# A change to a kernel

A Trainium2 kernel in raw Bass for eight cores. Each change is traced through the code before it is run; then its result is given, and at the end why.

## The inputs

From the reference program:

~~~python
D_MODEL = 2048
BATCH = 4
SEQ = 2048
DEPTH = 1
DEC_BATCH = 128
DEC_SEQ = 4
PAST_LEN = 16384
D_MIX = D_MODEL
D_POOL = D_MIX // 2
D_SSM = D_MIX - D_POOL
POOL_WINDOWS = (2, 4, 8, 16)
N_POOL_GROUPS = len(POOL_WINDOWS)
POOL_GROUP_DIM = D_POOL // N_POOL_GROUPS
POOL_BUF = max(POOL_WINDOWS) - 1
SSM_GROUP_CH = 16
N_SSM_GROUPS = D_SSM // SSM_GROUP_CH
SSM_STATE = 64
N_MEM = 256
N_XHEADS = 4
XHEAD_DIM = D_MODEL // N_XHEADS
D_FF = 5632
CONV_W = 3
CONV_BUF = CONV_W - 1
ALPHA = (2.0 * DEPTH) ** 0.25
BETA = (8.0 * DEPTH) ** -0.25
LN_EPS = 1e-5
~~~

The reference program's inputs, by name, type and shape, before any split over the cores:

~~~text
x_prompt: float32 [4, 2048, 2048]
x_sample: float32 [128, 4, 2048]
mem_prompt: float32 [4, 256, 2048]
state_pool: float32 [1, 128, 15, 1024]
state_ssm_re: float32 [1, 128, 64, 64]
state_ssm_im: float32 [1, 128, 64, 64]
state_conv: float32 [1, 128, 2, 5632]
cache_mem_k: float32 [1, 128, 256, 4, 512]
cache_mem_v: float32 [1, 128, 256, 4, 512]
w_in: float32 [1, 2048, 2048]
w_pool: float32 [1, 4, 256, 256]
pool_scale: float32 [1, 1024]
lambda_re: float32 [1, 64, 64]
lambda_im: float32 [1, 64, 64]
log_step: float32 [1, 64]
b_re: float32 [1, 64, 64, 16]
b_im: float32 [1, 64, 64, 16]
c_re: float32 [1, 64, 16, 64]
c_im: float32 [1, 64, 16, 64]
d_skip: float32 [1, 1024]
w_glu: float32 [1, 1024, 1024]
b_glu: float32 [1, 1024]
w_out: float32 [1, 2048, 2048]
ln1_g: float32 [1, 2048]
ln1_b: float32 [1, 2048]
w_q: float32 [1, 2048, 2048]
w_k: float32 [1, 2048, 2048]
w_v: float32 [1, 2048, 2048]
w_o: float32 [1, 2048, 2048]
ln2_g: float32 [1, 2048]
ln2_b: float32 [1, 2048]
w_gate: float32 [1, 2048, 5632]
w_up: float32 [1, 2048, 5632]
conv_w: float32 [1, 3, 5632]
conv_b: float32 [1, 5632]
w_down: float32 [1, 5632, 2048]
ln3_g: float32 [1, 2048]
ln3_b: float32 [1, 2048]
~~~

## The kernel

This version passes the check below. Parts that the changes do not touch are left out, as marked.

~~~python
import numpy as np
import contextlib
import concourse.bass as bass
import concourse.mybir as mybir
from concourse.bass_utils import run_bass_kernel_spmd
F32 = mybir.dt.float32
BF16 = mybir.dt.bfloat16
AF = mybir.ActivationFunctionType
ALU = mybir.AluOpType
AX = mybir.AxisListType
NCORES = 8
D = 2048
KC = 16
# ... lines 14 to 18 left out
FC = 44
# ... lines 20 to 22 left out
NOWN = 1024
NSMP = 64
NCOL = NOWN + 2 + NSMP
C_SMP = NOWN + 2
ALPHA = 2.0 ** 0.25
EPS = 1e-5
# ... lines 29 to 34 stand in the diff
MR = 81
ZR = MR + 1
NPW = 48
NGRP = 6
F0 = (0, 4, 12, 20, 28, 36, FC)
SCALE = float(HD) ** -0.5
POOL_M = (1, 3, 5)
# ... lines 42 to 44 left out
OFF_AT = 69760
OFF_UUP = 100352
OFF_BT = 104640
# ... lines 48 to 54 left out
OFF_LNT = 196896
OFF_MISC = 198656
OFF_PARAM = 211712
WS_SLOT = 8192
# ... lines 59 to 69 left out
    def up(self, name, key, by=1):
        s = self.sem(name)
        self.count[name] += by
        self.table[name, key] = self.count[name]
        return s, by
    def dma(self, name, key):
        return self.up(name, key, 16)
    def at(self, name, key):
        return self.sem(name), (1 if self.known is None else self.known[name, key])
# ... lines 79 to 86 left out
        self.bank, self.before, self.after, self.level, self.turn = [], [], [], {}, 0
    def new(self, bank=None, drains=1):
        if bank is None:
            bank, self.turn = self.turn % 6, self.turn + 1
        self.bank.append(bank)
        self.before.append(self.level.get(bank, 0))
        self.level[bank] = self.before[-1] + drains
        self.after.append(self.level[bank])
        return len(self.bank) - 1
def build_program(nc, sig, io):
    def din(name, shape):
        io["ins"][name] = nc.dram_tensor(name, list(shape), F32, kind="ExternalInput").ap()
        return io["ins"][name]
    def dout(name, shape):
        return nc.dram_tensor(name, list(shape), F32, kind="ExternalOutput").ap()
    def sb(name, shape, dt, off):
        nbytes = int(np.prod(shape[1:])) * (2 if dt == BF16 else 4)
        assert off % 32 == 0 and off + nbytes <= SB_END, (name, off, nbytes)
        return nc.alloc_sbuf_tensor_at(name, list(shape), dt, offset=SB_BASE + off).ap()
# ... lines 106 to 122 left out
    xr = din("xr", [128, KC, NCOL])
# ... lines 124 to 130 left out
    w_o = din("w_o", [8, 128, KC, 256])
    kTs = din("kTs", [16, 128, KC, NMEM])
    vs = din("vs", [16, 128, 2, D])
    w_gate = din("w_gate", [22, 128, KC, 256])
    w_up = din("w_up", [22, 128, KC, 256])
    w_down = din("w_down", [NGRP, 8, 128, 8, 256])
# ... lines 137 to 147 left out
    yT = dout("yT", [128, KC, NCOL])
# ... lines 149 to 201 left out
    SP = sb("SP", [128, 32, 2, K1], F32, 161792)
# ... lines 203 to 212 left out
    TMP = [sb("TMP%d" % par, [128, 2, 128], F32, o + 1024 * par) for par in range(2)]
# ... lines 214 to 219 stand in the diff
    LNT = [sb("LNT%d" % i, [128, NCOL], F32, OFF_LNT + i * 4384) for i in range(3)]
    ONES = sb("ONES", [128, 128], F32, OFF_PARAM)
    GB = [sb("GB%d" % i, [128, 2, KC], F32, OFF_PARAM + 512 + 128 * i) for i in range(3)]
    GBA = [sb("GBA%d" % i, [128, 2, KC], F32, OFF_LNT + 13152 + 128 * i) for i in range(2)]
    KT = sb("KT", [128, KC, NMEM], BF16, OFF_XT)
    VV = sb("VV", [128, 2, D], BF16, OFF_XT + 8192)
# ... lines 226 to 232 stand in the diff
    o = OFF_XT
    GE = [sb("GE%d" % i, [128, NCOL], F32, o + 4384 * i) for i in range(2)]; o += 8768
    CA = sb("CA", [128, C_SMP], F32, o); o += 4128
# ... lines 236 to 242 left out
    UE = [sb("UE%d" % i, [128, NCOL], BF16, OFF_XT + 20288 + 2208 * (i + 1)) for i in range(2)]
    ACTG = [sb("ACTG%d" % i, [128, 8, NCOL], BF16, OFF_BT + 17440 * i) for i in range(2)]
    tiles = Tiles()
# ... lines 246 to 273 left out
    t_z = {(m, hf): tiles.new(B_BF + hf, drains=1 + 2 * hf) for m in range(8) for hf in range(2)}
    t_glu = [[tiles.new() for _ in BLOCKS] for _ in range(8)]
    t_out, t_kv = [], {}
    for b in range(8):
# ... lines 278 to 286 stand in the diff
    t_q = [[tiles.new() for _ in BLOCKS] for _ in range(16)]
    att = [(128, 128 * t, h, None) for t in range(8) for h in range(NH)]
    att += [(2, 1024, h, None) for h in range(NH)] + [(4, None, h, q) for q in range(16) for h in range(NH)]
    NA = len(att)
    t_s, t_pt, t_o = {}, {}, {}
    for i in range(NA + 2):
        if i < NA:
            t_s[i] = tiles.new(drains=2)
        if 0 <= i - 1 < NA:
# ... lines 296 to 317 stand in the diff
        return PS[b] if b < 6 else PSBF[b - 6]
    def full(t):
        return sig.sem("tile_full"), t + 1
    def fill(t):
        assert sig.up("tile_full", t)[1] == 1 and sig.count["tile_full"] == t + 1, t
        return sig.sem("tile_full"), 1
    def free(t):
        return sig.sem("bank%d_drained" % tiles.bank[t]), before[t]
    def drain(t):
        return sig.up("bank%d_drained" % tiles.bank[t], t)
    def drained(t, n=None):
        v = tiles.after[t] if n is None else before[t] + n
# ... lines 330 to 340 stand in the diff
        w_free[key] = last_in.get(slot)
        last_in[slot] = last_tile
        w_view[key] = buf[:, 0:kcw * ncols].rearrange("p (k n) -> p k n", n=ncols)
# ... lines 344 to 348 left out
    for b in range(8):
        plan_load("main", j, ("out", b), KC, 256, t_out[2 * b + 1][2]); j += 1
        plan_load("main", j, ("k", b), KC, 256, t_kv["k", b]); j += 1
    for k in KV_REST:
# ... lines 353 to 372 stand in the diff
    sc_view = lambda v: v.rearrange("p s c -> p (s c)")
    smp_iq = lambda v: v.rearrange("p (i q) -> p q i", q=16)
    def pe_program(pe):
        for src, half, s8 in U_ORDER:
# ... lines 377 to 396 left out
        for src, i in TR_ORDER:
# ... lines 398 to 512 left out
        for m in range(8):
            for hf in range(2):
                t = t_z[m, hf]
                pe.wait_ge(*free(t))
                for jj in range(8):
                    ins = pe.transpose(out=bank(t)[:, jj * ZR:jj * ZR + MR],
# ... lines 519 to 533 stand in the diff
                            ins.then_inc(*fill(t))
# ... lines 535 to 538 left out
        def memory_block(kind, b):
            W, t = w_view[kind, b], t_kv[kind, b]
# ... lines 541 to 547 left out
            ins.then_inc(*fill(t))
        for b in range(8):
            linear("out", KC, 2 * b + 2, ABT, t_out, first=2 * b)
# ... lines 551 to 581 stand in the diff
        pe.wait_ge(*drained(t_q[15][2]))
        for i in range(NA + 2):
            if i < NA:
# ... lines 585 to 606 left out
            if 0 <= i - 2 < NA:
# ... lines 608 to 614 left out
                for dc in range(4):
                    for mt in range(2):
                        ins = pe.matmul(out=bank(t)[:, dc * 128:dc * 128 + n], lhsT=V[:, mt, (4 * h + dc) * 128:(4 * h + dc + 1) * 128],
# ... lines 618 to 631 stand in the diff
                    for t in grid:
                        pe.wait_ge(*free(t))
                    for kc in range(KC):
                        for t, (c0, c1) in zip(grid, BLOCKS):
                            ins = pe.matmul(out=bank(t)[:, 0:c1 - c0], lhsT=W[:, kc, (f % 2) * 128:(f % 2) * 128 + 128],
                                            rhs=AT[:, kc, c0:c1], start=(kc == 0), stop=(kc == KC - 1))
                            if kc == KC - 1:
                                ins.then_inc(*fill(t))
        def down(gi):
            nf = n_f(gi)
            pe.wait_ge(*sig.at("act_g", F0[gi + 1] - 1))
            for mo in range(16):
                W = w_view["d", gi, mo // 2]
# ... lines 645 to 648 left out
                for fl in range(nf):
                    for t, (c0, c1) in zip(t_dn[gi, mo], BLOCKS):
                        ins = pe.matmul(out=bank(t)[:, 0:c1 - c0], lhsT=W[:, fl, (mo % 2) * 128:(mo % 2) * 128 + 128],
# ... lines 652 to 663 stand in the diff
        return eng.tensor_copy(out=out, in_=src)
    def tr_copies(eng, me):
        eng.wait_ge(*sig.at("table_step", "last_y"))
        for n, (src, i) in enumerate(TR_ORDER):
# ... lines 668 to 677 left out
    def act_program(act):
# ... lines 679 to 686 left out
        for src, half, s8 in U_ORDER:
# ... lines 688 to 757 left out
        for mo in range(8):
            for t, (c0, c1) in zip(t_glu[mo], BLOCKS):
                act.wait_ge(*full(t))
                if n >= 2:
                    act.wait_ge(*sig.at("glu_mul", n - 2))
# ... lines 763 to 797 stand in the diff
            act.wait_ge(*full(t))
            act.activation(out=STG[kind, b], in_=v, func=AF.Copy).then_inc(*drain(t))
# ... lines 800 to 816 stand in the diff
        for i in range(NA + 2):
            if i < NA:
# ... lines 819 to 838 left out
        for f in range(FC):
            ta, tb, tc = t_g[f]
            ge, ue = GE[f % 2], UE[f % 2]
            act.wait_ge(*full(ta))
            if f >= 2:
                act.wait_ge(*sig.at("conv_t", (f - 2, "w0")))
# ... lines 845 to 856 stand in the diff
            act.wait_ge(*drained(tc))
            act.activation(out=SCV[:, f, :, :], in_=GS[:, :, 4:6], func=AF.Copy).then_inc(*sig.up("scv_done", f))
# ... lines 859 to 865 left out
            if f >= 1:
                act.wait_ge(*sig.at("act_g", f - 1))
            act.activation(out=SL[:, 0:C_SMP], in_=CA, func=AF.Silu).then_inc(*sig.up("silu", (f, 0)))
# ... lines 869 to 875 stand in the diff
            k = key or step_n[0]
# ... lines 877 to 879 left out
        tt = lambda out, a, b, op: dve.tensor_tensor(out=out, in0=a, in1=b, op=op)
# ... lines 881 to 906 left out
        step(dve.reciprocal(out=sm["den"], in_=sm["den"]))
# ... lines 908 to 1006 left out
        def t_mats(q):
            for par in range(2):
# ... lines 1009 to 1015 left out
                for gi in range(2):
                    g = 2 * (2 * q + gi) + par
                    ins = dve.scalar_tensor_tensor(out=TDO[q % 2][par][:, gi, 0:128], in0=IDB, scalar=DSK[:, g:g + 1],
# ... lines 1019 to 1038 left out
        for mo in range(8):
            for t, (c0, c1) in zip(t_glu[mo], BLOCKS):
                dve.wait_ge(*drained(t))
                if n == 0:
                    dve.wait_ge(*drained(t_z[7, 0]))
                    dve.wait_ge(*drained(t_z[7, 1]))
# ... lines 1045 to 1093 stand in the diff
                t, S_ = t_s[i], SM[i % 4]
                dve.wait_ge(*full(t))
                dve.reduce_max(out=S_[0:n, 0:1], in_=bank(t)[0:n, 0:NMEM], axis=AX.X).then_inc(*drain(t))
# ... lines 1097 to 1102 left out
            if 0 <= i - 1 < NA:
# ... lines 1104 to 1106 left out
                if i - 1 >= 4:
# ... lines 1108 to 1115 stand in the diff
        def conv(gi):
            for f in range(F0[gi], F0[gi + 1]):
                tc = t_g[f][2]
                ge, ue = GE[f % 2], UE[f % 2]
                dve.wait_ge(*full(tc))
                dve.wait_ge(*drained(tc, 1))
                if f >= 1:
                    dve.wait_ge(*sig.at("conv_as", f - 1))
                if f == 0:
                    dve.wait_ge(*sig.at("conv_hist", 0))
                dve.tensor_copy(out=GS[:, :, 0:2], in_=SCV[:, f, :, :])
                dve.tensor_copy(out=GS[:, :, 2:6], in_=smp_iq(bank(tc)[:, 298:362])).then_inc(*drain(tc))
                if f >= 2:
                    dve.wait_ge(*sig.at("act_g", f - 2))
                for t, (c0, c1) in list(zip(t_up[f], BLOCKS))[1:]:
                    dve.wait_ge(*full(t))
                    dve.tensor_copy(out=ue[:, c0:c1], in_=bank(t)[:, 0:c1 - c0]).then_inc(*drain(t))
                w0, w1 = CW[:, f, 0:1], CW[:, f, 1:2]
                dve.wait_ge(*sig.at("conv_a", f))
                dve.wait_ge(*sig.at("ge_halo", f))
                pair = lambda v, a, n: v[:, a:a + 2 * n].rearrange("p (s k) -> p s k", k=n)
                stt(CA[:, 64:896], ge[:, 0:832], w1, CA[:, 64:896])
                stt(CA[:, 0:64], ge[:, 961:1025], w1, CA[:, 0:64])
                ca_end = pair(CA, 896, 65)[:, :, 1:65]
                stt(ca_end, pair(ge, 832, 65)[:, :, 0:64], w1, ca_end).then_inc(*sig.up("conv_t", (f, "w1")))
                dve.wait_ge(*sig.at("conv_t", (f, "w1")))
                stt(CA[:, 128:896], ge[:, 0:768], w0, CA[:, 128:896])
                ca_two = pair(CA, 0, 64)
                stt(ca_two, pair(ge, 896, 65)[:, :, 0:64], w0, ca_two)
                stt(ca_end, pair(ge, 768, 64), w0, ca_end).then_inc(*sig.up("conv_t", (f, "w0")))
                dve.wait_ge(*sig.at("conv_as", f))
                dve.wait_ge(*drained(tc))
                stt(AS, GS[:, :, 1:5], w1, AS).then_inc(*sig.up("conv_t", (f, "s1")))
                dve.wait_ge(*sig.at("conv_t", (f, "s1")))
                stt(AS, GS[:, :, 0:4], w0, AS).then_inc(*sig.up("conv_t", (f, "s0")))
                dve.wait_ge(*sig.at("silu", (f, 1)))
                dve.wait_ge(*drained(t_up[f][0]))
                dve.wait_ge(*drained(t_up[f][2]))
# ... lines 1154 to 1159 stand in the diff
                    dve.wait_ge(*full(t))
# ... lines 1161 to 1180 stand in the diff
        for st in range(m // 2 + 1):
# ... lines 1182 to 1201 left out
        tt = lambda out, a, b, op: eng.tensor_tensor(out=out, in0=a, in1=b, op=op)
        own = SBF[:, ri, gs, 1:65].rearrange("p g (b k) -> p g b k", k=16)
        loc = SP[:, gs, ri, 64:128].rearrange("p g (b k) -> p g b k", k=16)
        last, x1, x2 = SP[:, gs, ri, 62], C[0][:, :, 0, 0], C[1][:, :, 0, 0]
# ... lines 1206 to 1219 left out
        eng.tensor_copy(out=own[:, :, :, 0], in_=HB[:, 4:8, ri, gs].rearrange("p b g -> p g b"))
        tt(own[:, :, :, 1:16], C[0], loc[:, :, :, 0:15], ALU.add).then_inc(*sig.up(name, gr))
    def pool_program(pool):
        def load(key, src):
            if w_free[key] is not None:
                pool.wait_ge(*full(w_free[key]))
            pool.dma_start(out=w_view[key], in_=src, max_dma_last_dim=8192).then_inc(*sig.dma(w_slot[key], key))
        tt = lambda out, a, b, op: pool.tensor_tensor(out=out, in0=a, in1=b, op=op)
# ... lines 1228 to 1296 left out
        def hstep(ins, key=None):
# ... lines 1298 to 1330 left out
        for k in range(4):
            load(*order[k])
            if k == 0:
                pool.dma_start(out=MT, in_=memT, max_dma_last_dim=8192).then_inc(*sig.dma("mem", 0))
        for i in range(2):
# ... lines 1336 to 1355 stand in the diff
            load(("q", b), w_q[b])
# ... lines 1357 to 1390 stand in the diff
        sp.dma_start(out=MV, in_=mvals).then_inc(*sig.dma("mv", 0))
        for n in ("bre", "bim", "cre", "cim"):
            sp.dma_start(out=sm[n], in_=ssm_in[n]).then_inc(*sig.dma("ld_" + n, 0))
        sp.dma_start(out=ONES, in_=ones_d).then_inc(*sig.dma("ones", 0))
        sp.dma_start(out=DSK, in_=dskT).then_inc(*sig.dma("dsk", 0))
        sp.dma_start(out=PSC, in_=pscale).then_inc(*sig.dma("psc", 0))
        sp.dma_start(out=BG, in_=b_glu).then_inc(*sig.dma("bglu", 0))
# ... lines 1398 to 1403 left out
        sp.dma_start(out=INVC, in_=invc).then_inc(*sig.dma("invc", 0))
        sp.wait_ge(*full(t_tr["o", 7]))
        sp.dma_start(out=PH, in_=poolT).then_inc(*sig.dma("hist", 0))
        sp.wait_ge(*sig.at("es_rolled", 7))
        sp.dma_start(out=s_pool, in_=PH).then_inc(*sig.dma("spool", 0))
        sp.wait_ge(*sig.at("pps", 7))
        sp.dma_start(out=p_pool, in_=PPS).then_inc(*sig.dma("ppool", 0))
        sp.wait_ge(*sig.at("pt_done", 7))
        sp.dma_start(out=H0, in_=h0_d).then_inc(*sig.dma("h0", 0))
        sp.wait_ge(*sig.at("hb", (1, 8)))
        sp.dma_start(out=p_ssm, in_=HB[:, 8, :, :]).then_inc(*sig.dma("p_ssm", 0))
        sp.wait_ge(*sig.at("h0_step", "out"))
        sp.dma_start(out=s_ssm, in_=H0).then_inc(*sig.dma("s_ssm", 0))
# ... lines 1417 to 1419 left out
        for kind, b in [("k", b) for b in range(8)] + KV_REST:
# ... lines 1421 to 1425 left out
        sp.dma_start(out=CW, in_=convw).then_inc(*sig.dma("cw", 0))
        sp.dma_start(out=FL, in_=flag).then_inc(*sig.dma("fl", 0))
        sp.dma_start(out=SCV, in_=convT).then_inc(*sig.dma("conv_hist", 0))
        sp.wait_ge(*sig.at("pcv_done", FC - 1))
# ... lines 1430 to 1438 stand in the diff
        @block.tensor
        def _(e):
            pe_program(e)
        @block.scalar
        def _(e):
# ... lines 1444 to 1478 left out
    sp = inp["state_pool"][0, 16 * c:16 * c + 16]
# ... lines 1480 to 1534 left out
    xr = _cols(own, xs, halo)
# ... lines 1536 to 1560 left out
    sh["w_gate"] = _tile_w(inp["w_gate"][0], 256)
    sh["w_up"] = _tile_w(inp["w_up"][0], 256)
    wd = inp["w_down"][0].reshape(FC, 128, 8, 256)
    wdp = np.zeros((NGRP, 8, 128, 8, 256), np.float32)
    for gi in range(NGRP):
# ... lines 1566 to 1581 left out
        sig = Signals(nc, stack, known)
# ... lines 1583 to 1586 left out
        _, _, counts = build_once(None)
        nc, ins, _ = build_once(counts)
# ... lines 1589 to 1592 left out
    nc, ins = build()
# ... lines 1594 to 1619 left out
        yT = o["yT"].transpose(1, 0, 2).reshape(D, NCOL)
# ... lines 1621 to 1638 left out
~~~

## The check

Each version is built for the chip and then run in the instruction-level simulator with its race detector on. The run must end, and the outputs must be finite and agree with the reference within bounds. A version can fail by a data race, a semaphore race, a deadlock, NaN or inf, wrong values, a read of memory that it has not written, or a refusal by the build. The simulator fills memory that was never written with NaN and refuses most reads of bytes that still belong to an earlier tile. The race detector takes semaphore waits and drains, with what follows from them, as order. Queue order serves between TensorE's matmuls and transposes, except in the row-tile case below; on another engine it does not order a compute instruction's write after an earlier compute instruction's read, whatever the distance. It also counts as data races, when nothing orders them, two engines on one PSUM bank and 32-partition quadrant, reads included; two matmuls from different row tiles of one tiling mode into one bank and quadrant; and two Pool instructions in which different Q7 cores both read or both write the same 16 partitions, the cores being counted from each operand's start partition. A wait on an engine's compute instruction covers its earlier compute instructions. Most reads of SBUF or PSUM bytes last written under another tensor's name are refused, padding included.

## Change 1, to the kernel above

~~~diff
--- before.py
+++ after.py
@@ -29,6 +29,7 @@
 BLOCKS = ((0, 364), (364, 728), (728, NCOL))
 SB_BASE = 16640
 SB_END = 212736
+PARTS = (((0, 3),), ((0, 2), (2, 3)), ((0, 2), (2, 3)))
 TWO_PI_LO = 6.283185
 MAGIC = 12582912.0
 K1 = 144
@@ -214,6 +215,8 @@
     Z2 = sb("Z2", [MR, 8, 16, 8, CH], BF16, 161792)
     ZT = sb("ZT", [128, 8, NCOL], BF16, OFF_AT)
     WS = [sb("ws%d" % i, [128, WS_SLOT // 2], BF16, OFF_WS + i * WS_SLOT) for i in range(4)]
+    WBT = [sb("wbt%d" % i, [128, WS_SLOT // 2], BF16, OFF_BT + i * WS_SLOT) for i in range(4)]
+    WAT = [sb("wat%d" % i, [128, WS_SLOT // 2], BF16, OFF_AT + i * WS_SLOT) for i in range(4)]
     RT = sb("RT", [128, KC, NCOL], F32, OFF_RT)
     AT = sb("AT", [128, KC, NCOL], BF16, OFF_AT)
     BT = sb("BTt", [128, KC, NCOL], BF16, OFF_BT)
@@ -226,7 +229,7 @@
     MT = sb("MT", [128, KC, NMEM], BF16, OFF_MT)
     STG = {}
     for i in range(16):
-        STG["kv"[i // 8], i % 8] = sb("STG%d" % i, [128, 2, 256], F32, OFF_AT + 2048 * i if i < 8 else OFF_BT + 2048 * (i - 8))
+        STG["kv"[i // 8], i % 8] = sb("STG%d" % i, [128, 2, 256], F32, OFF_AT + 2048 * i if i < 8 else OFF_BT + 18496 + 2048 * (i - 8))
     QT, OT = BT, AT
     PB = [sb("PB%d" % i, [128, 2, 256], BF16, OFF_LNT + 1024 * i) for i in range(4)]
     SM = [sb("SM%d" % i, [128, 8], F32, OFF_LNT + 4096 + 32 * i) for i in range(4)]
@@ -278,9 +281,13 @@
         t_out += [[tiles.new() for _ in BLOCKS] for _ in range(2)]
         t_kv["k", b] = tiles.new(drains=2)
     t_ln = {}
-    def plan_ln(i):
-        t_ln[i] = ([tiles.new(drains=2) for _ in BLOCKS], [tiles.new() for _ in BLOCKS])
-    plan_ln(0)
+    def cols(i, p):
+        b0, b1 = PARTS[i][p]
+        return BLOCKS[b0][0], BLOCKS[b1 - 1][1]
+    def plan_ln(i, p):
+        b0, b1 = PARTS[i][p]
+        t_ln[i, p] = ([tiles.new(drains=2) for _ in range(b0, b1)], [tiles.new() for _ in range(b0, b1)])
+    plan_ln(0, 0)
     KV_REST = [("v", b) for b in range(8)]
     for k in KV_REST:
         t_kv[k] = tiles.new(drains=2)
@@ -296,22 +303,38 @@
             t_pt[i - 1] = tiles.new(B_BF + (i - 1) % 2)
         if 0 <= i - 2 < NA:
             t_o[i - 2] = tiles.new()
-    t_wo = [[tiles.new() for _ in BLOCKS] for _ in range(16)]
-    plan_ln(1)
+    def plan_parts(i, grid):
+        for p, (b0, b1) in enumerate(PARTS[i]):
+            for mo in range(16):
+                for b in range(b0, b1):
+                    grid[mo][b] = tiles.new()
+                if p == 1 and mo == 1:
+                    plan_ln(i, 0)
+        plan_ln(i, 1)
+    t_wo = [[None] * 3 for _ in range(16)]
+    plan_parts(1, t_wo)
     t_g, t_up, t_dn = {}, {}, {}
     def n_f(gi):
         return F0[gi + 1] - F0[gi]
-    def plan_gu(gi):
-        for f in range(F0[gi], F0[gi + 1]):
+    def plan_gu(fs):
+        for f in fs:
             t_g[f] = (tiles.new(), tiles.new(), tiles.new(drains=2))
             t_up[f] = [tiles.new() for _ in BLOCKS]
-    plan_gu(0)
-    for gi in range(NGRP):
-        if gi + 1 < NGRP:
-            plan_gu(gi + 1)
+    t_g[0], t_up[0], t_g[1] = [None] * 3, [None] * 3, [None] * 3
+    FIRST = ((t_g[0], "g", 0), (t_up[0], "u", 0), (t_g[1], "g", 1))
+    for b0, b1 in PARTS[1]:
+        for grid, kind, f in FIRST:
+            for b in range(b0, b1):
+                grid[b] = tiles.new(drains=2 if kind == "g" and b == 2 else 1)
+    t_up[1] = [tiles.new() for _ in BLOCKS]
+    plan_gu(range(2, F0[1]))
+    for gi in range(NGRP - 2):
+        plan_gu(range(F0[gi + 1], F0[gi + 2]))
         for mo in range(16):
             t_dn[gi, mo] = [tiles.new() for _ in BLOCKS]
-    plan_ln(2)
+    plan_gu(range(F0[NGRP - 1], FC))
+    t_last = [[None] * 3 for _ in range(16)]
+    plan_parts(2, t_last)
     before = tiles.before
     def bank(t):
         b = tiles.bank[t]
@@ -330,11 +353,15 @@
         return sig.sem("bank%d_drained" % tiles.bank[t]), v
     w_slot, w_free, w_view, last_in = {}, {}, {}, {}
     def plan_load(ring, i, key, kcw, ncols, last_tile):
-        slot = {"main": i % 4, "gu": i % 3, "dn": "3" + "ab"[i % 2], "ip": "p%d" % (i % 2)}[ring]
+        slot = {"main": i % 4, "gu": i % 3, "dn": "3" + "ab"[i % 2], "ip": "p%d" % (i % 2), "bt": "bt%d" % i, "last": "l%d" % i}[ring]
         if ring == "dn":
             buf = WS[3][:, 2048 * (i % 2):2048 * (i % 2) + 2048]
         elif ring == "ip":
             buf = WIP[i % 2].rearrange("p k n -> p (k n)")
+        elif ring == "bt":
+            buf = WBT[i - 4]
+        elif ring == "last":
+            buf = (WS[i // 2] if i < 8 else WAT[i // 2 - 4])[:, 2048 * (i % 2):2048 * (i % 2) + 2048]
         else:
             buf = WS[slot]
         w_slot[key] = "ws%s_loaded" % slot
@@ -353,20 +380,30 @@
         plan_load("main", j, k, KC, 256, t_kv[k]); j += 1
     for b in range(8):
         plan_load("main", j, ("q", b), KC, 256, t_q[2 * b + 1][2]); j += 1
+    for b in range(4, 8):
+        last_in["bt%d" % b] = t_s[NA - 1]
     for q in range(16):
         i_last = 36 + 4 * q + 3
         plan_load("main", j, ("sk", q), KC, NMEM, t_s[i_last]); j += 1
         plan_load("main", j, ("sv", q), 2, D, t_o[i_last]); j += 1
     for b in range(8):
-        plan_load("main", j, ("wo", b), KC, 256, t_wo[2 * b + 1][2]); j += 1
+        if b < 4:
+            plan_load("main", j, ("wo", b), KC, 256, t_wo[2 * b + 1][2]); j += 1
+        else:
+            plan_load("bt", b, ("wo", b), KC, 256, t_wo[2 * b + 1][2])
     last_in["3a"] = last_in["3b"] = last_in[3]
     for b in range(22):
         plan_load("gu", 2 * b, ("g", b), KC, 256, t_g[2 * b + 1][2])
         plan_load("gu", 2 * b + 1, ("u", b), KC, 256, t_up[2 * b + 1][2])
     j = 0
-    for gi in range(NGRP):
+    for gi in range(NGRP - 2):
         for nb in range(8):
             plan_load("dn", j, ("d", gi, nb), n_f(gi), 256, t_dn[gi, 2 * nb + 1][2]); j += 1
+    for nb in range(8):
+        for k in range(2):
+            n = (6, 4, 0, 2, 8, 10, 12, 14)[nb] + k
+            last_in["l%d" % n] = last_in["3" + "ab"[k]] if n >= 6 and n < 8 else last_in[n // 2] if n < 6 else t_up[FC - 1][2]
+            plan_load("last", n, ("d", NGRP - 2 + k, nb), 8, 256, t_last[2 * nb + 1][2])
     def w_ready(key):
         return sig.at(w_slot[key], key)
     bc = lambda v, n: v.unsqueeze(2).to_broadcast([128, 32, n])
@@ -519,15 +556,15 @@
                                        in_=Z2[:, m, 8 * hf + jj, :, :].rearrange("p g c -> p (g c)"),
                                        identity=IDB[0:MR, 0:MR])
                 ins.then_inc(*fill(t))
-        def linear(kind, kcw, nout, src, grid, per=2, first=0):
+        def linear(kind, kcw, nout, src, grid, per=2, first=0, blocks=(0, 3)):
             for mo in range(first, nout):
                 W = w_view[kind, mo // per]
                 if mo % per == 0:
                     pe.wait_ge(*w_ready((kind, mo // per)))
-                for t in grid[mo]:
+                for t in grid[mo][blocks[0]:blocks[1]]:
                     pe.wait_ge(*free(t))
                 for kc in range(kcw):
-                    for t, (c0, c1) in zip(grid[mo], BLOCKS):
+                    for t, (c0, c1) in list(zip(grid[mo], BLOCKS))[blocks[0]:blocks[1]]:
                         ins = pe.matmul(out=bank(t)[:, 0:c1 - c0], lhsT=W[:, kc, (mo % per) * 128:(mo % per) * 128 + 128],
                                         rhs=src[:, kc, c0:c1], start=(kc == 0), stop=(kc == kcw - 1))
                         if kc == kcw - 1:
@@ -551,31 +588,32 @@
             if b == 0:
                 pe.wait_ge(*sig.at("mem", 0))
             memory_block("k", b)
-        def ln_sums(i):
+        def ln_sums(i, p):
             if i == 0:
                 pe.wait_ge(*sig.at("ones", 0))
             for k, name in ((0, "ln_s1"), (1, "ln_s2")):
-                pe.wait_ge(*sig.at(name, (i, 15)))
-                for t, (c0, c1) in zip(t_ln[i][k], BLOCKS):
+                pe.wait_ge(*sig.at(name, (i, p, 15)))
+                for t, (c0, c1) in zip(t_ln[i, p][k], BLOCKS[slice(*PARTS[i][p])]):
                     pe.wait_ge(*free(t))
                     pe.matmul(out=bank(t)[:, 0:c1 - c0], lhsT=ONES, rhs=LNT[k][:, c0:c1], start=True, stop=True).then_inc(*fill(t))
-        def first_two(pairs, i):
+        def first_few(pairs, i, p):
+            blocks = slice(*PARTS[i][p])
             for _, grid in pairs:
-                for t in grid:
+                for t in grid[blocks]:
                     pe.wait_ge(*free(t))
             for kc in range(KC):
-                pe.wait_ge(*sig.at("ln_out", (i, kc)))
+                pe.wait_ge(*sig.at("ln_out", (i, p, kc)))
                 for lw, grid in pairs:
-                    for t, (c0, c1) in zip(grid, BLOCKS):
+                    for t, (c0, c1) in zip(grid[blocks], BLOCKS[blocks]):
                         ins = pe.matmul(out=bank(t)[:, 0:c1 - c0], lhsT=lw[:, kc, :], rhs=AT[:, kc, c0:c1],
                                         start=(kc == 0), stop=(kc == KC - 1))
                         if kc == KC - 1:
                             ins.then_inc(*fill(t))
-        ln_sums(0)
+        ln_sums(0, 0)
         for kind, b in KV_REST:
             memory_block(kind, b)
         pe.wait_ge(*w_ready(("q", 0)))
-        first_two([(w_view["q", 0][:, :, 128 * k:128 * k + 128], t_q[k]) for k in range(2)], 0)
+        first_few([(w_view["q", 0][:, :, 128 * k:128 * k + 128], t_q[k]) for k in range(2)], 0, 0)
         linear("q", KC, 16, AT, t_q, first=2)
         pe.wait_ge(*drained(t_q[15][0]))
         pe.wait_ge(*drained(t_q[15][1]))
@@ -618,14 +656,19 @@
                                         rhs=PB[(i - 2) % 4][:, 1, mt * 128:mt * 128 + n], start=(mt == 0), stop=(mt == 1))
                 ins.then_inc(*fill(t))
         pe.wait_ge(*drained(t_o[NA - 1]))
-        linear("wo", KC, 16, OT, t_wo)
-        ln_sums(1)
+        linear("wo", KC, 16, OT, t_wo, blocks=PARTS[1][0])
+        linear("wo", KC, 2, OT, t_wo, blocks=PARTS[1][1])
+        ln_sums(1, 0)
+        linear("wo", KC, 16, OT, t_wo, first=2, blocks=PARTS[1][1])
+        ln_sums(1, 1)
         pe.wait_ge(*w_ready(("g", 0)))
         pe.wait_ge(*w_ready(("u", 0)))
-        first_two([(w_view["g", 0][:, :, 0:128], t_g[0]), (w_view["u", 0][:, :, 0:128], t_up[0])], 1)
+        first_chunks = [(w_view[kind, 0][:, :, 128 * f:128 * f + 128], grid) for grid, kind, f in FIRST]
+        first_few(first_chunks, 1, 0)
+        first_few(first_chunks, 1, 1)
         def gate_up(gi):
             for f in range(max(F0[gi], 1), F0[gi + 1]):
-                for kind, grid in (("g", t_g[f]), ("u", t_up[f])):
+                for kind, grid in (("g", t_g[f]), ("u", t_up[f]))[1 if f == 1 else 0:]:
                     W = w_view[kind, f // 2]
                     if f % 2 == 0:
                         pe.wait_ge(*w_ready((kind, f // 2)))
@@ -652,12 +695,37 @@
                                         rhs=ACTG[gi % 2][:, fl, c0:c1], start=(fl == 0), stop=(fl == nf - 1))
                         if fl == nf - 1:
                             ins.then_inc(*fill(t))
+        def down_last(mos, p):
+            blocks = slice(*PARTS[2][p])
+            for mo in mos:
+                for t in t_last[mo][blocks]:
+                    pe.wait_ge(*free(t))
+            for k in range(2):
+                gi = NGRP - 2 + k
+                pe.wait_ge(*sig.at("act_g", F0[gi + 1] - 1))
+                for mo in mos:
+                    W = w_view["d", gi, mo // 2]
+                    pe.wait_ge(*w_ready(("d", gi, mo // 2)))
+                    for fl in range(8):
+                        for t, (c0, c1) in zip(t_last[mo][blocks], BLOCKS[blocks]):
+                            ins = pe.matmul(out=bank(t)[:, 0:c1 - c0], lhsT=W[:, fl, (mo % 2) * 128:(mo % 2) * 128 + 128],
+                                            rhs=ACTG[gi % 2][:, fl, c0:c1], start=(k == 0 and fl == 0), stop=(k == 1 and fl == 7))
+                            if k == 1 and fl == 7:
+                                ins.then_inc(*fill(t))
         gate_up(0)
-        for gi in range(NGRP):
-            if gi + 1 < NGRP:
-                gate_up(gi + 1)
+        for gi in range(NGRP - 2):
+            gate_up(gi + 1)
             down(gi)
-        ln_sums(2)
+        gate_up(NGRP - 1)
+        down_last((0, 1, 2), 0)
+        for mo in range(3, 16):
+            down_last((mo,), 0)
+        for mo in range(2):
+            down_last((mo,), 1)
+        ln_sums(2, 0)
+        for mo in range(2, 16):
+            down_last((mo,), 1)
+        ln_sums(2, 1)
     def evacuate(eng, is_act, out, src):
         if is_act:
             return eng.activation(out=out, in_=src, func=AF.Copy)
@@ -763,35 +831,45 @@
                 act.activation(out=SG[n % 2][:, 0:c1 - c0], in_=bank(t)[:, 0:c1 - c0], func=AF.Sigmoid,
                                bias=BG[:, mo:mo + 1]).then_inc(*drain(t))
                 n += 1
-        def square(i, grid, mo):
-            act.wait_ge(*drained(grid[mo][2]))
+        def square(i, p, grid, mo):
+            c0, c1 = cols(i, p)
+            act.wait_ge(*drained(grid[mo][PARTS[i][p][1] - 1]))
             if mo >= 1:
-                act.wait_ge(*sig.at("ln_s2", (i, mo - 1)))
-            act.activation(out=LNT[2], in_=RT[:, mo, :], func=AF.Square).then_inc(*sig.up("ln_sq", (i, mo)))
-        def means(i):
-            s1 = t_ln[i][0]
-            for b, (c0, c1) in enumerate(BLOCKS):
+                act.wait_ge(*sig.at("ln_s2", (i, p, mo - 1)))
+            act.activation(out=LNT[2][:, c0:c1], in_=RT[:, mo, c0:c1], func=AF.Square).then_inc(*sig.up("ln_sq", (i, p, mo)))
+        def means(i, p):
+            s1 = t_ln[i, p][0]
+            blocks = BLOCKS[slice(*PARTS[i][p])]
+            for b, (c0, c1) in enumerate(blocks):
                 p1 = bank(s1[b])[:, 0:c1 - c0]
                 act.wait_ge(*full(s1[b]))
                 act.activation(out=LNT[0][:, c0:c1], in_=p1, func=AF.Copy, scale=1.0 / D).then_inc(*drain(s1[b]))
                 if b == 0:
-                    act.wait_ge(*sig.at("ln_s2", (i, 15)))
+                    act.wait_ge(*sig.at("ln_s2", (i, p, 15)))
                 act.activation(out=LNT[2][:, c0:c1], in_=p1, func=AF.Square, scale=1.0 / D).then_inc(*drain(s1[b]))
-            for b, (c0, c1) in enumerate(BLOCKS):
-                act.wait_ge(*sig.at("ln_var", (i, b)))
-                act.activation(out=LNT[2][:, c0:c1], in_=LNT[1][:, c0:c1], func=AF.Sqrt).then_inc(*sig.up("ln_std", (i, b)))
+            for b, (c0, c1) in enumerate(blocks):
+                act.wait_ge(*sig.at("ln_var", (i, p, b)))
+                act.activation(out=LNT[2][:, c0:c1], in_=LNT[1][:, c0:c1], func=AF.Sqrt).then_inc(*sig.up("ln_std", (i, p, b)))
             act.wait_ge(*sig.at("gb%d" % i, 1))
-        def gains(i, kc):
-            act.wait_ge(*sig.at("ln_norm_v", (i, kc)))
-            out = AT[:, kc, :] if i < 2 else RT[:, kc, :]
-            act.activation(out=out, in_=RT[:, kc, :], func=AF.Identity, scale=GB[i][:, 0, kc:kc + 1],
-                           bias=GB[i][:, 1, kc:kc + 1]).then_inc(*sig.up("ln_out", (i, kc)))
+        def gains(i, p, kc):
+            c0, c1 = cols(i, p)
+            act.wait_ge(*sig.at("ln_norm", (i, p, kc)))
+            out = AT[:, kc, c0:c1] if i < 2 else RT[:, kc, c0:c1]
+            act.activation(out=out, in_=RT[:, kc, c0:c1], func=AF.Identity, scale=GB[i][:, 0, kc:kc + 1],
+                           bias=GB[i][:, 1, kc:kc + 1]).then_inc(*sig.up("ln_out", (i, p, kc)))
         def layer_norm(i, grid):
             for mo in range(16):
-                square(i, grid, mo)
-            means(i)
+                square(i, 0, grid, mo)
+            square(i, 1, grid, 0)
+            square(i, 1, grid, 1)
+            means(i, 0)
             for kc in range(KC):
-                gains(i, kc)
+                gains(i, 0, kc)
+                if kc + 2 < 16:
+                    square(i, 1, grid, kc + 2)
+            means(i, 1)
+            for kc in range(KC):
+                gains(i, 1, kc)
         def memory_out(kind, b):
             t = t_kv[kind, b]
             v = bank(t).rearrange("p (t c) -> p t c", t=2)
@@ -800,17 +878,18 @@
             out = KT[:, 2 * b:2 * b + 2, :] if kind == "k" else VV[:, :, 256 * b:256 * b + 256]
             act.activation(out=out, in_=v, func=AF.Copy).then_inc(*drain(t))
         for mo in range(16):
-            square(0, t_out, mo)
+            square(0, 0, t_out, mo)
             if mo % 2:
                 memory_out("k", mo // 2)
-        means(0)
+        means(0, 0)
         act.wait_ge(*sig.at("st_first", 7))
         for kc in range(KC):
-            gains(0, kc)
+            gains(0, 0, kc)
             if kc < len(KV_REST):
                 memory_out(*KV_REST[kc])
-        act.wait_ge(*sig.at("st_rest", ("v", 7)))
         for mo in range(16):
+            if mo == 8:
+                act.wait_ge(*sig.at("st_rest", ("v", 7)))
             for t, (c0, c1) in zip(t_q[mo], BLOCKS):
                 act.wait_ge(*full(t))
                 act.activation(out=QT[:, mo, c0:c1], in_=bank(t)[:, 0:c1 - c0], func=AF.Copy, scale=SCALE).then_inc(*drain(t))
@@ -845,12 +924,15 @@
             act.activation(out=ge[:, 0:364], in_=bank(ta)[:, 0:364], func=AF.Copy).then_inc(*drain(ta))
             act.wait_ge(*full(tb))
             act.activation(out=ge[:, 364:728], in_=bank(tb)[:, 0:364], func=AF.Copy).then_inc(*drain(tb))
-            act.wait_ge(*full(tc))
-            act.activation(out=ge[:, 728:C_SMP], in_=bank(tc)[:, 0:C_SMP - 728], func=AF.Copy).then_inc(*drain(tc))
-            act.wait_ge(*full(t_up[f][0]))
-            if f >= 2:
-                act.wait_ge(*sig.at("act_g", f - 2))
-            act.activation(out=ue[:, 0:364], in_=bank(t_up[f][0])[:, 0:364], func=AF.Copy).then_inc(*drain(t_up[f][0]))
+            for what in (("up", "last") if f == 0 else ("last", "up")):
+                if what == "last":
+                    act.wait_ge(*full(tc))
+                    act.activation(out=ge[:, 728:C_SMP], in_=bank(tc)[:, 0:C_SMP - 728], func=AF.Copy).then_inc(*drain(tc))
+                else:
+                    act.wait_ge(*full(t_up[f][0]))
+                    if f >= 2:
+                        act.wait_ge(*sig.at("act_g", f - 2))
+                    act.activation(out=ue[:, 0:364], in_=bank(t_up[f][0])[:, 0:364], func=AF.Copy).then_inc(*drain(t_up[f][0]))
             act.wait_ge(*drained(tc, 1))
             act.activation(out=ge[:, 896:C_SMP:65], in_=ge[:, 896:C_SMP:65], func=AF.Copy, scale=FL[:, 0:1]).then_inc(*sig.up("ge_halo", f))
             act.activation(out=PCV[:, f, :], in_=ge[:, 960:C_SMP:65], func=AF.Copy).then_inc(*sig.up("pcv_done", f))
@@ -869,7 +951,7 @@
             act.wait_ge(*sig.at("conv_t", (f, "s0")))
             act.activation(out=SL[:, C_SMP:NCOL].rearrange("p (i q) -> p q i", q=16), in_=AS,
                            func=AF.Silu).then_inc(*sig.up("silu", (f, 1)))
-        layer_norm(2, [t_dn[NGRP - 1, mo] for mo in range(16)])
+        layer_norm(2, t_last)
     def dve_program(dve):
         step_n = [0]
         def step(ins, key=None):
@@ -1045,49 +1127,85 @@
                 ins = tt(ABT[:, 8 + mo, c0:c1], SG[n % 2][:, 0:c1 - c0], ZT[:, mo, c0:c1], ALU.mult)
                 ins.then_inc(*sig.up("glu_mul", n))
                 n += 1
-        def residual(i, grid):
-            for mo in range(16):
-                if i == 0 and mo % 4 == 0:
-                    dve.wait_ge(*sig.at("xr%d" % (mo // 4), 0))
-                for b, (t, (c0, c1)) in enumerate(zip(grid[mo], BLOCKS)):
-                    dve.wait_ge(*full(t))
-                    x = RT[:, mo, c0:c1]
-                    if i == 0:
-                        dve.scalar_tensor_tensor(out=x, in0=x, scalar=ALPHA, in1=bank(t)[:, 0:c1 - c0], op0=ALU.mult,
-                                                 op1=ALU.add).then_inc(*drain(t))
-                    else:
-                        dve.wait_ge(*(sig.at("ln_scaled", (0, mo)) if i == 1 else drained(t_dn[NGRP - 2, mo][2])))
-                        tt(x, x, bank(t)[:, 0:c1 - c0], ALU.add).then_inc(*drain(t))
-                square_sum(i, mo)
-        def square_sum(i, mo):
-            dve.wait_ge(*sig.at("ln_sq", (i, mo)))
+        def residual(i, p, grid, mo):
+            if i == 0 and mo % 4 == 0:
+                dve.wait_ge(*sig.at("xr%d" % (mo // 4), 0))
+            if mo == 15:
+                square_sum(i, p, 14)
+            for b in range(*PARTS[i][p]):
+                t, (c0, c1) = grid[mo][b], BLOCKS[b]
+                dve.wait_ge(*full(t))
+                x = RT[:, mo, c0:c1]
+                if i == 0:
+                    dve.scalar_tensor_tensor(out=x, in0=x, scalar=ALPHA, in1=bank(t)[:, 0:c1 - c0], op0=ALU.mult,
+                                             op1=ALU.add).then_inc(*drain(t))
+                else:
+                    dve.wait_ge(*(sig.at("ln_scaled", (0, mo)) if i == 1 else drained(t_dn[NGRP - 3, mo][2])))
+                    tt(x, x, bank(t)[:, 0:c1 - c0], ALU.add).then_inc(*drain(t))
+            if mo == 15:
+                square_sum(i, p, 15)
+            elif mo:
+                square_sum(i, p, mo - 1)
+        def square_sum(i, p, mo):
+            c0, c1 = cols(i, p)
+            s, x = LNT[1][:, c0:c1], LNT[2][:, c0:c1]
+            dve.wait_ge(*sig.at("ln_sq", (i, p, mo)))
             if mo:
-                dve.wait_ge(*sig.at("ln_s2", (i, mo - 1)))
-                tt(LNT[1], LNT[1], LNT[2], ALU.add).then_inc(*sig.up("ln_s2", (i, mo)))
+                dve.wait_ge(*sig.at("ln_s2", (i, p, mo - 1)))
+                tt(s, s, x, ALU.add).then_inc(*sig.up("ln_s2", (i, p, mo)))
             else:
-                dve.tensor_copy(out=LNT[1], in_=LNT[2]).then_inc(*sig.up("ln_s2", (i, mo)))
-        def layer_norm(i):
-            s1, s2 = t_ln[i]
-            for b, (c0, c1) in enumerate(BLOCKS):
+                dve.tensor_copy(out=s, in_=x).then_inc(*sig.up("ln_s2", (i, p, mo)))
+        def deviations(i, p):
+            s1, s2 = t_ln[i, p]
+            blocks = BLOCKS[slice(*PARTS[i][p])]
+            for b, (c0, c1) in enumerate(blocks):
                 var = LNT[1][:, c0:c1]
                 dve.wait_ge(*full(s2[b]))
                 dve.wait_ge(*drained(s1[b]))
                 dve.scalar_tensor_tensor(out=var, in0=bank(s2[b])[:, 0:c1 - c0], scalar=1.0 / D, in1=LNT[2][:, c0:c1],
                                          op0=ALU.mult, op1=ALU.subtract).then_inc(*drain(s2[b]))
                 dve.wait_ge(*drained(s2[b]))
-                dve.tensor_scalar(out=var, in0=var, scalar1=EPS, scalar2=None, op0=ALU.add).then_inc(*sig.up("ln_var", (i, b)))
-            for b, (c0, c1) in enumerate(BLOCKS):
-                dve.wait_ge(*sig.at("ln_std", (i, b)))
-                dve.reciprocal(out=LNT[1][:, c0:c1], in_=LNT[2][:, c0:c1]).then_inc(*sig.up("ln_rstd", (i, b)))
-            normalize(dve, "v", i, list(range(KC)))
-            if i < 2:
-                dve.wait_ge(*sig.at("gba", 0))
-                for kc in range(KC):
-                    dve.wait_ge(*sig.at("ln_out", (i, kc)))
-                    dve.tensor_scalar(out=RT[:, kc, :], in0=RT[:, kc, :], scalar1=GBA[i][:, 0, kc:kc + 1], scalar2=GBA[i][:, 1, kc:kc + 1],
-                                      op0=ALU.mult, op1=ALU.add).then_inc(*sig.up("ln_scaled", (i, kc)))
-        residual(0, t_out)
-        layer_norm(0)
+                dve.tensor_scalar(out=var, in0=var, scalar1=EPS, scalar2=None, op0=ALU.add).then_inc(*sig.up("ln_var", (i, p, b)))
+            for b, (c0, c1) in enumerate(blocks):
+                dve.wait_ge(*sig.at("ln_std", (i, p, b)))
+                dve.reciprocal(out=LNT[1][:, c0:c1], in_=LNT[2][:, c0:c1]).then_inc(*sig.up("ln_rstd", (i, p, b)))
+            for b in range(len(blocks)):
+                dve.wait_ge(*sig.at("ln_rstd", (i, p, b)))
+        def normalize(i, p, kcs):
+            c0, c1 = cols(i, p)
+            for kc in kcs:
+                x = RT[:, kc, c0:c1]
+                tt(x, x, LNT[0][:, c0:c1], ALU.subtract).then_inc(*sig.up("ln_mid", (i, p, kc)))
+            for kc in kcs:
+                x = RT[:, kc, c0:c1]
+                dve.wait_ge(*sig.at("ln_mid", (i, p, kc)))
+                tt(x, x, LNT[1][:, c0:c1], ALU.mult).then_inc(*sig.up("ln_norm", (i, p, kc)))
+        def rescale(i, kcs):
+            dve.wait_ge(*sig.at("gba", 0))
+            for kc in kcs:
+                dve.wait_ge(*sig.at("ln_out", (i, len(PARTS[i]) - 1, kc)))
+                dve.tensor_scalar(out=RT[:, kc, :], in0=RT[:, kc, :], scalar1=GBA[i][:, 0, kc:kc + 1], scalar2=GBA[i][:, 1, kc:kc + 1],
+                                  op0=ALU.mult, op1=ALU.add).then_inc(*sig.up("ln_scaled", (i, kc)))
+        def layer_norm(i, grid):
+            for mo in range(16):
+                residual(i, 0, grid, mo)
+            residual(i, 1, grid, 0)
+            residual(i, 1, grid, 1)
+            deviations(i, 0)
+            for k in range(0, KC, 2):
+                normalize(i, 0, (k, k + 1))
+                if k + 2 < 16:
+                    residual(i, 1, grid, k + 2)
+                    residual(i, 1, grid, k + 3)
+            deviations(i, 1)
+            for k in range(0, KC, 2):
+                normalize(i, 1, (k, k + 1))
+        for mo in range(16):
+            residual(0, 0, t_out, mo)
+        deviations(0, 0)
+        for k in range(0, KC, 2):
+            normalize(0, 0, (k, k + 1))
+        rescale(0, range(KC))
         for i in range(NA + 1):
             if i < NA:
                 n = att[i][0]
@@ -1108,8 +1226,7 @@
                     dve.wait_ge(*full(t_o[i - 5]))
                 dve.tensor_copy(out=PB[(i - 1) % 4][:, 1, :].rearrange("p (t k) -> p t k", t=2)[:, :, 0:n],
                                 in_=bank(t)[:, 0:256].rearrange("p (t k) -> p t k", t=2)[:, :, 0:n]).then_inc(*drain(t))
-        residual(1, t_wo)
-        layer_norm(1)
+        layer_norm(1, t_wo)
         def stt(out, in0, sc, in1):
             return dve.scalar_tensor_tensor(out=out, in0=in0, scalar=sc, in1=in1, op0=ALU.mult, op1=ALU.add)
         dve.wait_ge(*sig.at("cw", 0))
@@ -1154,6 +1271,8 @@
                 if gi >= 2 and f == F0[gi]:
                     dve.wait_ge(*full(t_dn[gi - 2, 15][2]))
                 tt(ACTG[gi % 2][:, f - F0[gi], :], SL, ue, ALU.mult).then_inc(*sig.up("act_g", f))
+                if gi == 0:
+                    rescale(1, range(4 * f, 4 * f + 4))
         def down(gi):
             for mo in range(16):
                 for t, (c0, c1) in zip(t_dn[gi, mo], BLOCKS):
@@ -1161,20 +1280,11 @@
                     dve.wait_ge(*(drained(t_dn[gi - 1, mo][2]) if gi else sig.at("ln_scaled", (1, mo))))
                     tt(RT[:, mo, c0:c1], RT[:, mo, c0:c1], bank(t)[:, 0:c1 - c0], ALU.add).then_inc(*drain(t))
         conv(0)
-        for gi in range(NGRP - 1):
+        for gi in range(NGRP - 2):
             conv(gi + 1)
             down(gi)
-        residual(2, [t_dn[NGRP - 1, mo] for mo in range(16)])
-        layer_norm(2)
-    def normalize(eng, me, i, kcs):
-        for b in range(3):
-            eng.wait_ge(*sig.at("ln_rstd", (i, b)))
-        for k in range(0, len(kcs), 2):
-            for kc in kcs[k:k + 2]:
-                eng.tensor_tensor(out=RT[:, kc, :], in0=RT[:, kc, :], in1=LNT[0], op=ALU.subtract).then_inc(*sig.up("ln_mid_" + me, (i, kc)))
-            for kc in kcs[k:k + 2]:
-                eng.wait_ge(*sig.at("ln_mid_" + me, (i, kc)))
-                eng.tensor_tensor(out=RT[:, kc, :], in0=RT[:, kc, :], in1=LNT[1], op=ALU.mult).then_inc(*sig.up("ln_norm_" + me, (i, kc)))
+        conv(NGRP - 1)
+        layer_norm(2, t_last)
     def pool_sums(eng, me, m):
         cur, curs, ci = E[m % 2], Es[m % 2], m % 2
         base = 4 if me == "pool" else 2
@@ -1336,20 +1446,22 @@
             pool.wait_ge(*sig.at("gb%d" % i, 1))
             ins = pool.tensor_scalar(out=GBA[i], in0=GB[i], scalar1=ALPHA, scalar2=None, op0=ALU.mult)
         ins.then_inc(*sig.up("gba", 0))
-        def chunk_sum(i, grid, mo):
-            pool.wait_ge(*drained(grid[mo][2]))
+        def chunk_sum(i, p, grid, mo):
+            c0, c1 = cols(i, p)
+            s = LNT[0][:, c0:c1]
+            pool.wait_ge(*drained(grid[mo][PARTS[i][p][1] - 1]))
             if mo == 1:
-                tt(LNT[0], RT[:, 0, :], RT[:, 1, :], ALU.add).then_inc(*sig.up("ln_s1", (i, mo)))
+                tt(s, RT[:, 0, c0:c1], RT[:, 1, c0:c1], ALU.add).then_inc(*sig.up("ln_s1", (i, p, mo)))
             elif mo > 1:
-                pool.wait_ge(*sig.at("ln_s1", (i, mo - 1)))
-                tt(LNT[0], LNT[0], RT[:, mo, :], ALU.add).then_inc(*sig.up("ln_s1", (i, mo)))
+                pool.wait_ge(*sig.at("ln_s1", (i, p, mo - 1)))
+                tt(s, s, RT[:, mo, c0:c1], ALU.add).then_inc(*sig.up("ln_s1", (i, p, mo)))
         n = 4
         for mo in range(16):
             if mo % 2:
                 for _ in range(2):
                     load(*order[n])
                     n += 1
-            chunk_sum(0, t_out, mo)
+            chunk_sum(0, 0, t_out, mo)
         for k in range(n, len(order)):
             load(*order[k])
         for b in range(8):
@@ -1357,34 +1469,34 @@
         for q in range(16):
             load(("sk", q), kTs[q])
             load(("sv", q), vs[q])
-        for b in range(4):
+        for b in range(8):
             load(("wo", b), w_o[b])
         for mo in range(16):
-            if mo % 2 == 1:
-                b = mo // 2 + 4
-                if b < 8:
-                    load(("wo", b), w_o[b])
-            chunk_sum(1, t_wo, mo)
-        load(("g", 0), w_gate[0])
-        load(("u", 0), w_up[0])
+            chunk_sum(1, 0, t_wo, mo)
+        for mo in range(16):
+            chunk_sum(1, 1, t_wo, mo)
+            if mo == 2:
+                load(("g", 0), w_gate[0])
+            if mo == 4:
+                load(("u", 0), w_up[0])
         def gate_up(gi):
             for b in range(F0[gi] // 2, F0[gi + 1] // 2):
                 if b:
                     load(("u", b), w_up[b])
                 if b + 1 < 22:
                     load(("g", b + 1), w_gate[b + 1])
-        last = [t_dn[NGRP - 1, mo] for mo in range(16)]
         gate_up(0)
-        for gi in range(NGRP):
-            if gi + 1 < NGRP:
-                gate_up(gi + 1)
+        for gi in range(NGRP - 2):
+            gate_up(gi + 1)
             for nb in range(8):
                 load(("d", gi, nb), w_down[gi, nb][:, 0:n_f(gi), :])
-                if gi == NGRP - 1 and nb >= 2:
-                    for mo in (2 * nb - 4, 2 * nb - 3):
-                        chunk_sum(2, last, mo)
-        for mo in range(12, 16):
-            chunk_sum(2, last, mo)
+        gate_up(NGRP - 1)
+        for nb in range(8):
+            for gi in (NGRP - 2, NGRP - 1):
+                load(("d", gi, nb), w_down[gi, nb])
+        for p in range(2):
+            for mo in range(16):
+                chunk_sum(2, p, t_last, mo)
     def sp_program(sp):
         for n in ("lstep", "lre", "lim"):
             sp.dma_start(out=sm[n], in_=ssm_in[n]).then_inc(*sig.dma("ld_" + n, 0))
@@ -1430,9 +1542,11 @@
         sp.dma_start(out=p_conv, in_=PCV).then_inc(*sig.dma("pcv", 0))
         sp.wait_ge(*sig.at("scv_done", FC - 1))
         sp.dma_start(out=s_conv, in_=SCV).then_inc(*sig.dma("scv", 0))
-        for q in range(8):
-            sp.wait_ge(*sig.at("ln_out", (2, 2 * q + 1)))
-            sp.dma_start(out=yT[:, 2 * q:2 * q + 2, :], in_=RT[:, 2 * q:2 * q + 2, :]).then_inc(*sig.dma("yT%d" % (q % 4), q // 4))
+        for p in range(2):
+            c0, c1 = cols(2, p)
+            for q in range(8):
+                sp.wait_ge(*sig.at("ln_out", (2, p, 2 * q + 1)))
+                sp.dma_start(out=yT[:, 2 * q:2 * q + 2, c0:c1], in_=RT[:, 2 * q:2 * q + 2, c0:c1]).then_inc(*sig.dma("yT%d" % (q % 4), (p, q)))
         for n in ("spool", "ppool", "p_ssm", "s_ssm", "st_first", "st_rest", "pcv", "scv", "yT0", "yT1", "yT2", "yT3"):
             sp.wait_ge(*sig.total(n))
     with nc.Block() as block:
~~~

### Trace

1. Hunks in order.
- `PARTS`: one column part for norm 0, two (blocks 0-1, block 2) for norms 1 and 2.
- `WBT`, `WAT`: four 8192-byte weight views each, over BT and AT.
- `STG` "v": moved to OFF_BT+18496.
- Tile plan: `plan_ln(i, p)`, `plan_parts`, the `FIRST` grids, `t_last`.
- `plan_load`: rings "bt" (sems wsbt4..7) and "last" (wsl0..15).
- PE: `linear` gets `blocks`; `ln_sums`, `first_few` and `down_last` work by part.
- ACT: `square`, `means`, `gains` by part; the `st_rest` wait moves to mo 8; `up`/`last` swap at f 0.
- DVE: residual, sums and norm by part; `rescale(1, ...)` moves into conv(0).
- Pool: chunk sums by part, new load order. SP: yT stored by part.

2. Space. BT is 16*1090*2 = 34880 bytes, 104640 to 139520. WBT ends at 104640+32768 = 137408. STG v starts at 123136 and ends at 139520, exactly BT's end. WAT ends at 69760+32768 = 102528, inside AT's 104640. Offsets 104640, 69760 and 18496 are multiples of 32. No assert is met.

3. Does QT overwrite STG v before its DMA has read it? Row mo of QT takes 2180 bytes, so mo 0..7 end at 17440, below 18496. mo 8 spans 17440 to 19620, and `if mo == 8:` waits `st_rest` ("v", 7) first. Closed.

4. WBT lies over QT. `last_in["bt%d" % b] = t_s[NA - 1]` makes the load wait for the last score tile. TensorE completes matmuls in program order, as the Trainium skill's TensorE page says, so all score reads of QT have ended. Later ACTG[0] and ACTG[1] overwrite WBT; the DVE write of act_g 0 follows full tiles of t_up[0], which come after every wo matmul. Each WBT byte is loaded before use, under its own semaphore.

5. Are wo weights still resident for the second pass? wo 0..3 fill the four WS slots, wo 4..7 the four WBT. `w_free` for the next users names `t_wo[2 * b + 1][2]`, a block of part 1, hence the last read. g0 is loaded after `chunk_sum(1, 1, .., 2)` and may wait as far as wo mo 5, u0 after `chunk_sum(1, 1, .., 4)` and as far as wo mo 7; PE gets there with drains from DVE and squares from ACT, neither of which waits for Pool's part-1 sums. No cycle.

6. Tile order against the assert in `fill`. Plan for wo: 32 tiles of part 0, p1 mo 0, mo 1, ln(1,0) as s1 b0, b1, s2 b0, b1, then mo 2..15, then ln(1,1). PE runs linear on (0,2), linear to mo 2 on (2,3), `ln_sums(1, 0)`, linear from 2, `ln_sums(1, 1)`. Same order. For t_last, `down_last((0, 1, 2), 0)` fills only at k 1, fl 7, mo by mo and block by block: also the plan's order. Its six tiles take six successive turns modulo 6, so six distinct banks, and no `start` clears another open group.

7. OT and AT are one tensor: can `gains(1, 0, kc)` overwrite attention output that wo still reads? It writes columns 0:728; the pending wo pass reads `src[:, kc, 728:1090]`. The part-0 pass ended before the ln tiles filled, and gains follow from those through `ln_norm`. The part-1 gains follow ln(1,1), after all wo. Disjoint or ordered.

8. Interleaving of ACT and DVE in `layer_norm`. DVE: residual p0 0..15, p1 0 and 1 (with square_sum 0), deviations 0, normalize 0 and 1, residual 2 (square_sum 1), residual 3 (square_sum 2), and so on. ACT: squares p0, squares p1 0 and 1, means, gains 0, square 2, gains 1, square 3.
First trip: square_sum 1 needs square 1, issued before means. Square_sum 2 needs square 2, behind gains 0, whose normalize is done; square 2 wants ln_s2 1, just given.
Middle, k 6: residual 8 wants square 7, behind gains 5; residual 9 wants square 8, behind gains 6, and normalize 6 has run.
Last, k 12: residual 15 calls square_sum 14 first, needing square 14 behind gains 12; square 15 then needs ln_s2 14 and drained 15, both available, and sits behind gains 13. Every sum 0..15 occurs once. No deadlock.

9. LNT bytes. Part-1 squares, sums and chunk sums touch 728:1090, while means and normalize of part 0 touch 0:728. `deviations` waits `drained(s1[b])`, covering both ACT reads of s1. Sqrt overwrites LNT[2] after `ln_var`; reciprocal overwrites LNT[1] after `ln_std`. DVE waits on its own `ln_rstd` and `ln_mid`, which matters because the Trainium skill's VectorE page warns that DRAIN does not make same-engine read-after-write safe. RT reads by Pool and ACT end before the sums matmuls, and normalize follows those through full(s2).

10. `first_few` twice. Label six successive banks a..f: p0 takes g0b0=a, g0b1=b, u0b0=c, u0b1=d, g1b0=e, g1b1=f; p1 takes g0b2=a, u0b2=b, g1b2=c. Would PE wait for c while ACT waits for g0b2? At f 0 the order is `("up", "last")`, so u0b0 is drained before ACT waits full(tc). The swap closes it. t_up[1] takes d, e, f: u0b1 is drained by DVE conv 0, g1b0 and g1b1 by ACT at f 1, neither needing t_up[1] beforehand. g0b2 and g1b2 are planned with two drains, matching the ACT and DVE reads. PE skips "g" at f 1 through `[1 if f == 1 else 0:]`. Weight g0 is released on t_g[1][2], the last of these reads.

11. `rescale(1, 4f..4f+3)` for f 0..3 covers 16 chunks before down(0) asks for `ln_scaled`. It waits `ln_out` of part 1, which ACT issues after part 0; a wait covers earlier instructions. For norm 0 the part index is 0. Nothing reads the unscaled RT after that.

12. "last" ring. nb 0 uses n 6, 7: WS[3] halves, released by "3a" and "3b", t_dn[3,13][2] and t_dn[3,15][2], matching the halves. n 4, 5 use WS[2], whose last user is gu index 41, t_up[41][2]. n 0, 1 use WS[0], index 42, t_g[43][2]; n 2, 3 use WS[1], index 43, t_up[43][2]. n 8..15 lie in WAT, released by t_up[43][2], the last read of AT. Slices are 8*256 = 2048 elements. All 16 stay resident for both parts, and Pool issues all loads before its norm-2 sums. PE runs gate_up(5) before needing them, so no load waits on a t_last tile.

13. Groups 4 and 5 use ACTG[0] and ACTG[1]; conv(5) waits for t_dn[3,15][2], the last reader of ACTG[1]. `down_last` waits for act_g 35 and 43. residual 2 waits `drained(t_dn[3, mo][2])`, and DVE drains down(3) before conv(5), the order in which PE fills.

14. yT: SP waits ln_out (2, p, 2q+1) and stores only that part's columns, which later gains do not touch. Shared yT sems are waited only by total. Twenty semaphore names are added; the total count is in left-out lines, so the limit cannot be tested.

15. Weighing: no fault followed from any hunk. The riskiest new access is the part-0 norm output written into AT while wo still reads OT; the column split in `gains` and `linear` closes it. The tightest wait chain is the bank of u0b0, closed by the swap at f 0. What remains is the left-out code, above all the semaphore total and what else occupied BT. The forecast is that the version passes.

Verdict before the run: it passes the check (chance of passing: 86 in 100).

### Result

The version passed the check. It also gave the right result on a Trainium2 chip.

## Why change 1 passed

A near version deadlocked:

~~~text
DeadlockException: Deadlock detected!
simulate(): machine quiescent with 5 timeline(s) still parked — deadlock:
  Core 0: ACT waits for PE, PE waits for ACT.
  Core 0: ACT is stuck at I-16497 (EventSemaphore, just before kernel.py:928): tile_full (Sem102) is 746 and must be >= 747. PE I-8105 (Matmult, kernel.py:608) would add 1, but comes 62 instructions after I-8043, where PE is stuck; 503 more instructions would add to it.
[cut]
~~~

From that version to this one:

~~~diff
--- before.py
+++ after.py
@@ -925,10 +925,13 @@
             act.wait_ge(*full(tb))
             act.activation(out=ge[:, 364:728], in_=bank(tb)[:, 0:364], func=AF.Copy).then_inc(*drain(tb))
-            act.wait_ge(*full(tc))
-            act.activation(out=ge[:, 728:C_SMP], in_=bank(tc)[:, 0:C_SMP - 728], func=AF.Copy).then_inc(*drain(tc))
-            act.wait_ge(*full(t_up[f][0]))
-            if f >= 2:
-                act.wait_ge(*sig.at("act_g", f - 2))
-            act.activation(out=ue[:, 0:364], in_=bank(t_up[f][0])[:, 0:364], func=AF.Copy).then_inc(*drain(t_up[f][0]))
+            for what in (("up", "last") if f == 0 else ("last", "up")):
+                if what == "last":
+                    act.wait_ge(*full(tc))
+                    act.activation(out=ge[:, 728:C_SMP], in_=bank(tc)[:, 0:C_SMP - 728], func=AF.Copy).then_inc(*drain(tc))
+                else:
+                    act.wait_ge(*full(t_up[f][0]))
+                    if f >= 2:
+                        act.wait_ge(*sig.at("act_g", f - 2))
+                    act.activation(out=ue[:, 0:364], in_=bank(t_up[f][0])[:, 0:364], func=AF.Copy).then_inc(*drain(t_up[f][0]))
             act.wait_ge(*drained(tc, 1))
             act.activation(out=ge[:, 896:C_SMP:65], in_=ge[:, 896:C_SMP:65], func=AF.Copy, scale=FL[:, 0:1]).then_inc(*sig.up("ge_halo", f))
~~~

Hardest point: the start of gate/up after norm 1. `FIRST` takes bank turns in two passes. Calling the six successive banks a to f, part 0 gives a, b to `t_g[0]`, c, d to `t_up[0]` and e, f to `t_g[1]`; part 1 gives a, b, c to their block-2 tiles. So the block-2 tile of `t_g[1]` reuses the bank of `t_up[0][0]`. `first_few` waits `free` on all three tiles before its first part-1 matmul.

In the near version ACT waited `full(tc)` at f 0 before draining `t_up[0][0]`: each engine held what the other needed. The message agrees. ACT stands at the wait before the `ge[:, 728:C_SMP]` copy, with `tile_full` 746 where 747 is needed. The adding matmul comes 62 instructions after PE's stop. From the third `free` wait, kc 0 to 14 take four instructions each (60), then one `ln_out` wait, then that first matmul: 62.

`for what in (("up", "last") if f == 0 else ("last", "up")):` drains `t_up[0][0]` first, so the third bank is freed. The rule comes from the code: a drain that a fill needs must not stand behind a wait for that fill.

The trace in hindsight. The forecast was right, and step 10 decided it: it laid out the banks, saw PE waiting for c against ACT waiting for `tc`, and named the swap. The near version's run confirms that this order is needed.

Step 14 is false in "Twenty semaphore names are added": the two new load rings bring 4 + 16, and `ln_mid` and `ln_norm` replace `ln_mid_v` and `ln_norm_v`, so 22 names are new and the net growth is 20. It also rested on left-out lines; the result settles its doubt about the semaphore total, and step 15's about what else occupied BT. The other banks, offsets and loop trips recount correctly.

To carry over. When a change fills tiles in two passes over a ring of banks, list each second-pass tile with the first-pass tile whose bank it reuses, and check that the draining engine reaches that drain before it waits for any tile of the second pass.
